# Hybrid transformer block: gated delta rule, sparse attention, gated mixing, MLP

A Trainium2 kernel in Tile, and a series of changes to it. Each change is traced through the code, then its result is given.

The kernel processes 16 meta tokens and 512 tokens through a gated delta-rule branch, a top-k attention branch, a mix of the two and an MLP. For each of eight heads, `proj_a` accumulates a projection in PSUM from split weights, and `conv` scales it by `rb`, applies a four-tap filter and a Silu. `products` turns key products and decay factors `E` into triangular blocks, which the generator `inverse` solves in steps that `advance` interleaves with the value and query heads, before the block merge and the recurrence over four token tiles. Tiles of one tag share a fixed number of slots, and the framework derives the semaphores from the recorded tile accesses, while `tc.issue_after` adds ordering edges between Exp and Silu instructions on the scalar engine.

## The inputs

The reference program's inputs, by name, type and shape:

~~~text
x: float32 [1, 512, 1024]
meta_tokens: float32 [16, 1024]
pre_mix_norm: float32 [1, 1024]
w_in: float32 [1, 1024, 8280]
conv_w: float32 [1, 4, 3072]
a_log: float32 [1, 8]
dt_bias: float32 [1, 8]
gdn_norm: float32 [1, 128]
w_branch_gdn: float32 [1, 1024, 1024]
w_branch_dsa: float32 [1, 1024, 1024]
w_out: float32 [1, 1024, 1024]
post_mix_norm: float32 [1, 1024]
pre_mlp_norm: float32 [1, 1024]
w_up: float32 [1, 1024, 4096]
w_down: float32 [1, 4096, 1024]
post_mlp_norm: float32 [1, 1024]
~~~

## The kernel

This version passes the check below. Parts that the changes do not touch are left out, as marked.

~~~python
import math
from contextlib import ExitStack
import numpy as np
import concourse.bass as bass
import concourse.tile as tile
from concourse import mybir
from concourse._compat import with_exitstack
F32 = mybir.dt.float32
F32R = mybir.dt.float32r
I32 = mybir.dt.int32
AF = mybir.ActivationFunctionType
ALU = mybir.AluOpType
AX = mybir.AxisListType
PSUM = bass.MemoryType.PSUM
DRAM = bass.MemoryType.DRAM
P = 128
D = 1024
KT = D // P
NM = 16
L = 512
T = NM + L
HT = T // 2
NH = 8
NT = L // P
DFF = 4096
EPS = 1e-6
BIG = 1e30
TOPK = 128
IDX_H = 8
IDX_D = 64
S4 = {"a": 4 * T, "b": 4 * L}
@with_exitstack
def hybrid_block(ctx: ExitStack, tc: tile.TileContext, io: dict, dbg=None):
    nc = tc.nc
    V, S, G, TE = nc.vector, nc.scalar, nc.gpsimd, nc.tensor
    def pool(name, bufs=1, stack=ctx, **kw):
        return stack.enter_context(tc.tile_pool(name=name, bufs=bufs, **kw))
    def f(ap):
        return ap.bitcast(F32)
# ... lines 40 to 49 left out
    def ptile(name, p=None):
        return (p or pp).tile([P, 512], F32, tag="ps", name=name)
    def stile(name):
        return ptile(name, sp)
    def const(name, shape, dt=F32, tag=None):
        return cst.tile(shape, dt, tag=tag or name, name=name)
    ident = const("ident", [P, P])
    G.memset(ident, 0.0)
    G.affine_select(ident, ident, pattern=[[-1, P]], compare_op=ALU.not_equal, fill=1.0, base=0, channel_multiplier=1)
    tri1 = wk.tile([P, 2, P], F32, tag="tb", name="tri1", bufs=2)
    tri, ones = tri1[:, 0, :], tri1[:, 1, :]
    one = const("one", [P, 1])
    G.memset(one, 1.0)
    G.memset(ones, 1.0)
    G.affine_select(tri, ones, pattern=[[1, P]], compare_op=ALU.is_ge, fill=0.0, base=0, channel_multiplier=-1)
    gT = const("gT", [P, KT])
    nc.sync.dma_start(gT, io["preT"])
# ... lines 67 to 72 left out
    def wload(src, n, name):
        raw = wp.tile([P, 1024], F32, tag="raw", name=f"raw_{name}", bufs=2)
        nc.sync.dma_start(raw[:, :n], src)
        hi = wp.tile([P, 1024], F32R, tag="hl", name=f"hi_{name}", bufs=5)
        lo = wp.tile([P, 1024], F32R, tag="hl", name=f"lo_{name}", bufs=5)
        S.copy(hi[:, :n], raw[:, :n])
        V.tensor_tensor(lo[:, :n], raw[:, :n], f(hi[:, :n]), ALU.subtract)
        return hi, lo
    def rsqrt(out, a, shape, tag):
        p, n = shape
        y, t, h = (wk.tile([P, 40], F32, tag=f"rs_{x}", name=f"{x}_{tag}")[:p, :n] for x in "yth")
# ... lines 84 to 86 left out
        for it in range(3):
            if n == 1:
                V.scalar_tensor_tensor(t, y, y, h, ALU.mult, ALU.mult)
            else:
                V.tensor_tensor(t, y, y, ALU.mult)
                V.tensor_tensor(t, t, h, ALU.mult)
            V.scalar_tensor_tensor(out if it == 2 else y, t, 1.5, y, ALU.add, ALU.mult)
    def negabs(out, a):
        V.tensor_scalar(out.bitcast(I32), a.bitcast(I32), -(2**31), None, ALU.bitwise_or)
    def tokcols(t):
        return (0, NM) if t == 0 else (NM + (t - 1) * P, P)
    nhi = npool.tile([P, KT, T], F32R, name="nhi")
    nlo = npool.tile([P, KT, T], F32R, name="nlo")
    rb = const("rb", [P, T])
    sqs = wk.tile([P, T], F32, tag="ca", name="sqs", bufs=2)
    xr_ = slots.tile([P, KT, T], F32, tag="s1", name="xr")
    for k in range(KT):
# ... lines 104 to 107 left out
        sq = sqs if k == 0 else wk.tile([P, T], F32, tag="ca", name=f"xsq{k}", bufs=2)
        S.activation(sq, xr, AF.Square)
        S.activation(nhi[:, k, :], xr, AF.Copy, scale=gT[:, k : k + 1])
        V.scalar_tensor_tensor(nlo[:, k, :], xr, gT[:, k : k + 1], f(nhi[:, k, :]), ALU.mult, ALU.subtract)
        if k:
            V.tensor_tensor(sqs, sqs, sq, ALU.add)
    def token_scales():
        ssn = stile("ssn")
        rn_a = const("rn_a", [P, 5])
        rn = const("rn", [P, 5])
        V.memset(rn_a, 1.0)
        for t in range(5):
            c, n = tokcols(t)
            TE.matmul(ssn[:n, t : t + 1], sqs[:, c : c + n], one, start=True, stop=True)
        V.tensor_scalar(rn_a[:, 1:5], ssn[:, 1:5], 1.0 / D, EPS, ALU.mult, ALU.add)
        V.tensor_scalar(rn_a[:NM, 0:1], ssn[:NM, 0:1], 1.0 / D, EPS, ALU.mult, ALU.add)
        rsqrt(rn, rn_a, (P, 5), "n")
        def rows():
            pb, pc = stile("pb"), stile("pc")
            for t in range(5):
                c, n = tokcols(t)
                dg = wk.tile([P, P], F32, tag="cb", name=f"dg{t}", bufs=2)
                V.tensor_scalar(dg[:n, :n], ident[:n, :n], rn[:n, t : t + 1], None, ALU.mult)
                if t:
                    TE.matmul(pb[:, c - NM : c - NM + n], ones, dg, start=True, stop=True)
                else:
                    TE.matmul(pc[:, :n], ones[:n, :], dg[:n, :n], start=True, stop=True)
            S.copy(rb[:, :NM], pc[:, :NM])
            S.copy(rb[:, NM:], pb)
        return rn, rows
    def proj_a(w, name, moving=None, m=P, full=True):
        hi, lo = w
        mh, ml, base = moving if moving is not None else (nhi, nlo, 0 if full else NM)
        parts = [(ptile(f"pa_{name}_{i}"), c, HT) for i, c in enumerate((0, HT))] if full else [(ptile(f"pa_{name}"), 0, L)]
        for pt, c, n in parts:
            for k in range(KT):
                ws, ms = slice(k * m, (k + 1) * m), slice(base + c, base + c + n)
                TE.matmul(pt[:m, :n], hi[:, ws], mh[:, k, ms], start=(k == 0), stop=False)
                TE.matmul(pt[:m, :n], hi[:, ws], ml[:, k, ms], start=False, stop=False)
                TE.matmul(pt[:m, :n], lo[:, ws], mh[:, k, ms], start=False, stop=(k == KT - 1))
        return parts
    misc = const("misc", [96, T])
    G.memset(misc[64:96, :], 0.0)
    for pt, c, n in proj_a(w_misc, "misc", m=88):
        S.copy(misc[:88, c : c + n], pt[:88, :n])
    scp = stile("scp")
    for t in range(1, 5):
        c, n = tokcols(t)
# ... lines 156 to 164 left out
    def small(name, n=5):
        return const(name, [P, n, NH])
# ... lines 167 to 184 left out
    V.scalar_tensor_tensor(gg, gg, -1.0, ea.rearrange("p (o h) -> p o h", o=1).to_broadcast([P, 5, NH]), ALU.mult, ALU.mult)
    gcp = stile("gcp")
    g4 = gg[:, 1:5, :].rearrange("p a b -> p (a b)")
    TE.matmul(gcp[:, 8:40], tri, g4, start=True, stop=True)
    TE.matmul(gcp[:NM, 0:8], tri[:NM, :NM], gg[:NM, 0, :], start=True, stop=True)
    TE.matmul(gcp[:, 48:80], ones, g4, start=True, stop=True)
    TE.matmul(gcp[:NM, 40:48], ones[:NM, :NM], gg[:NM, 0, :], start=True, stop=True)
    gc, gl = small("gc"), small("gl")
    for dst, o in ((gc, 0), (gl, 40)):
# ... lines 194 to 200 left out
    S.activation(kts, kts, AF.Exp)
    gtp = stile("gtp")
    TE.transpose(gtp[:32, 0:P], gc[:, 1:5, :].rearrange("p a b -> p (a b)"), ident)
    TE.transpose(gtp[:NH, P : P + NM], gc[:NM, 0, :], ident[:NM, :NM])
    gts = wk.tile([32, P + NM], F32, tag="cb", name="gts", bufs=2)
    V.tensor_copy(gts[:, 0:P], gtp[:32, 0:P])
    V.tensor_copy(gts[:NH, P : P + NM], gtp[:NH, P : P + NM])
    gcd = dr.tile([32, P], F32, name="gcd")
    gcdm = dr.tile([NH, NM], F32, name="gcdm")
    G.dma_start(gcd, gts[:, 0:P])
    G.dma_start(gcdm, gts[:NH, P : P + NM])
    egts = wk.tile([P, T], F32, tag="cb", name="egts", bufs=2)[:32, :P]
    last_exp = S.activation(egts, gts[:, 0:P], AF.Exp)
    egcd = dr.tile([32, P], F32, name="egcd")
    E = slots.tile([P, 32, P], F32, tag="s2", name="E")
    for h in range(NH):
        G.dma_start(E[:, 4 * h : 4 * h + 4, :], gcd.rearrange("(o j h) c -> h o j c", o=1, h=NH)[h].broadcast_to([P, NT, P]))
    G.dma_start(egcd, egts)
    zsp = cst.tile([P, 1024], F32, tag="st", name="zsp", bufs=2)[:NM]
    Em, Lmm = (zsp[:, o : o + P].rearrange("p (h s) -> p h s", s=NM) for o in (768, 896))
    G.dma_start(Em, gcdm.rearrange("(o a) b -> o a b", o=1).broadcast_to([NM, NH, NM]))
    ngc = small("ngc")
    V.tensor_scalar(ngc, gc, -1.0, None, ALU.mult)
    for h in range(NH):
        S.activation(Em[:, h, :], Em[:, h, :], AF.Abs, bias=ngc[:NM, 0, h : h + 1])
    def decay_abs(h):
        for i in range(4 * h, 4 * h + 4):
            S.activation(E[:, i, :], E[:, i, :], AF.Abs, bias=ngc[:, 1 + i % 4, h : h + 1])
    if dbg:
        dbg("misc", misc[:88]); dbg("gc", gc); dbg("beta", beta)
    silu = []
    def conv(g, c0, parts_of, out, name):
        cv = wk.tile([P, T], F32, tag="cv", name=f"cv_{name}", bufs=2)
        for pt, c, n in parts_of:
            S.copy(cv[:, c : c + n], pt[:, :n])
        V.tensor_tensor(cv, cv, rb, ALU.mult)
        y = wk.tile([P, T], F32, tag="y", name=f"cy_{name}", bufs=2)[:, : T - c0]
        S.activation(y, cv[:, c0:], AF.Copy, scale=convw[:, g, 3:4])
        for s in range(1, 4):
            o = max(c0, s)
            V.scalar_tensor_tensor(y[:, o - c0 :], cv[:, o - s : T - s], convw[:, g, 3 - s : 4 - s], y[:, o - c0 :], ALU.mult, ALU.add)
        with tc.issue_after(last_exp.ins):
            silu.append(S.activation(y if out is None else out, y, AF.Silu))
        return y
    kT = slots.tile([P, NH, T], F32, tag="s1", name="kT")
    ssk = const("ssk", [P, 2, 5, 4])
    G.memset(ssk[:, :, 0, :], 1.0)
    rk = const("rk", [P, 2, 5, 4])
    a1, a2, a3 = (small(x) for x in ("a1", "a2", "a3"))
    LD = 4 * (32 * P + 32)
    ld = [dr.tile([16, LD], F32, name=f"ld{x}") for x in range(2)]
    lam = slots.tile([P, 4096], F32, tag="s6", name="lam")
    lhs = slots.tile([P, 32, P], F32, tag="s3", name="lhs")
    lt = lam[:, 0:1024].rearrange("p (r s) -> p r s", s=32)
    XL = lam[:, 1024:3072].rearrange("p (i c) -> p i c", c=64)
    L1 = lam[:, 3072:4096].rearrange("p (i c) -> p i c", c=32)
    def keys(h):
        w = wload(io["w_k"][h], 1024, f"k{h}")
        sq = conv(8 + h, 0, proj_a(w, f"k{h}"), kT[:, h, :], f"k{h}")
        S.activation(sq, kT[:, h, :], AF.Square)
        ps = stile(f"kss{h}")
        for t in range(5):
            c, n = tokcols(t)
            TE.matmul(ps[:n, t : t + 1], sq[:, c : c + n], one, start=True, stop=True)
        x = h // 4
        S.copy(ssk[:, x, 1:5, h % 4], ps[:, 1:5])
        S.copy(ssk[:NM, x, 0, h % 4 : h % 4 + 1], ps[:NM, 0:1])
    def products(x):
        nonlocal last_exp
        h0 = 4 * x
        with tc.issue_after(silu[-1].ins):
            for h in range(h0, h0 + 4):
                e = E[:, 4 * h : 4 * h + 4, :]
                last_exp = S.activation(e, e, AF.Exp, scale=-1.0)
            if x == 0:
                last_exp = S.activation(Em, Em, AF.Exp, scale=-1.0)
        hh = slice(h0, h0 + 4)
        V.tensor_scalar(ssk[:, x], ssk[:, x], EPS, None, ALU.add)
        rsqrt(rk[:, x].rearrange("p a b -> p (a b)"), ssk[:, x].rearrange("p a b -> p (a b)"), (P, 20), f"k{x}")
        V.tensor_tensor(a2[:, :, hh], rk[:, x], beta[:, :, hh], ALU.mult)
        V.tensor_tensor(a1[:, :, hh], a2[:, :, hh], rk[:, x], ALU.mult)
        V.scalar_tensor_tensor(a3[:, :, hh], a1[:, :, hh], -1.0, egc[:, :, hh], ALU.mult, ALU.mult)
        for h in range(h0, h0 + 4):
            gp = stile(f"gp{h}")
            for j in range(NT):
                kt = kT[:, h, NM + j * P : NM + (j + 1) * P]
                TE.matmul(gp[:, j * P : (j + 1) * P], kt, kt, start=True, stop=True)
            for j in range(NT):
                V.scalar_tensor_tensor(lhs[:, 4 * h + j, :], gp[:, j * P : (j + 1) * P], a1[:, 1 + j, h : h + 1], E[:, 4 * h + j, :], ALU.mult, ALU.mult)
        ii = slice(16 * x, 16 * x + 16)
        G.dma_start(ld[x][:, : P * P].rearrange("i (c s) -> c i s", s=P), lhs[:, ii, :])
        for b in range(4):
            q = slice(64 * x + 16 * b, 64 * x + 16 * b + 16)
            G.dma_start(lt[q], ld[x].rearrange("i (b q) -> b i q", b=4)[b][:, : 32 * P].rearrange("i (r c) -> i r c", c=P)[:, :, 0:32])
        for q in range(2):
            r1, r2 = slice(64 * q, 64 * q + 32), slice(64 * q + 32, 64 * q + 64)
            G.tensor_copy(L1[r2, ii, :], lhs[r2, ii, r1])
        G.tensor_copy(XL[64:128, ii, :], lhs[64:128, ii, 0:64])
    for h in range(NH):
        keys(h)
        if h > 3:
            decay_abs(2 * h - 8)
            decay_abs(2 * h - 7)
        if h == 5:
            products(0)
    products(1)
    gpm = stile("gpm")
    for h in range(NH):
        TE.matmul(gpm[:NM, h * NM : (h + 1) * NM], kT[:, h, 0:NM], kT[:, h, 0:NM], start=True, stop=True)
    for h in range(NH):
        V.scalar_tensor_tensor(Lmm[:, h, :], gpm[:NM, h * NM : (h + 1) * NM], a1[:NM, 0, h : h + 1], Em[:, h, :], ALU.mult, ALU.mult)
    G.affine_select(E, E, pattern=[[0, 32], [1, P]], compare_op=ALU.is_ge, fill=0.0, base=0, channel_multiplier=-1)
    xd = dr.tile([2, 4, 16, 32, 32], F32, name="xd")
    yd = dr.tile([2, 4, 16, 32, 32], F32, name="yd")
    lm_ = dr.tile([NH, NM, NM], F32, name="lm_")
    ym_ = dr.tile([NH, NM, NM], F32, name="ym_")
    G.dma_start(lm_.rearrange("h r s -> r h s"), Lmm)
    def substitute(nlane, n, lt, x, tmp):
        G.memset(x, 0.0)
        G.memset(x.rearrange("p a b -> p (a b)")[:, 0 : n * n : n + 1], 1.0)
        for s in range(n - 1):
            a, b = n - 1 - s, s + 1
            tv = tmp[:, : a * b].rearrange("p (a b) -> p a b", b=b)
            V.tensor_tensor(tv, lt[:, s + 1 :, s : s + 1].to_broadcast([nlane, a, b]), x[:, s : s + 1, :b].to_broadcast([nlane, a, b]), ALU.mult)
            V.tensor_tensor(x[:, s + 1 :, :b], x[:, s + 1 :, :b], tv, ALU.subtract)
            yield
        V.tensor_copy(tmp.rearrange("p (a b) -> p a b", b=n), x.rearrange("p a b -> p b a"))
    Ym = const("Ym", [NM, NH, NM])
    Y = [slots.tile([P, S4[x]], F32, tag=f"s4{x}", name=f"Y{x}")[:, :2048].rearrange("p (i c) -> p i c", c=P) for x in "ab"]
    def inverse():
        lx, ltmp = (wk.tile([P, 1024], F32, tag="tb", name=f"sub{x}", bufs=2) for x in range(2))
        xl = lx.rearrange("p (a b) -> p a b", b=32)
# ... lines 333 to 340 left out
        for x in range(2):
            ii = slice(16 * x, 16 * x + 16)
            for b in range(4):
                r = slice(32 * b, 32 * b + 32)
                G.dma_start(Y[x][r, :, r], yd[x, b].rearrange("i s c -> s i c"))
                if b < 3:
                    G.dma_start((XL[r, ii, r] if b < 2 else L1[r, ii]), xd[x, b].rearrange("i r s -> r i s"))
        yield
        zl, zx = (zsp[:NH, o : o + 256].rearrange("p (a b) -> p a b", b=NM) for o in (0, 256))
        G.dma_start(zl, lm_)
        zt = zsp[:NH, 512:768]
        yield from substitute(NH, NM, zl, zx, zt)
        G.dma_start(ym_.rearrange("h s c -> h (s c)"), zt)
        G.dma_start(Ym, ym_.rearrange("h s c -> s h c"))
    inv = inverse()
    def advance(n):
        for _ in range(n):
            next(inv, None)
    vb = slots.tile([P, 32, P], F32, tag="s5", name="vb")
    vbm = cst.tile([NM, NH, P], F32, tag="st", name="vbm", bufs=2)
    for h in range(NH):
        w = wload(io["w_v"][h], 1024, f"v{h}")
        vT = conv(16 + h, 0, proj_a(w, f"v{h}"), None, f"v{h}")
        advance(3)
        ps, pm = stile(f"vtp{h}"), stile(f"vtm{h}")
        for j in range(NT):
            TE.transpose(ps[:, j * P : (j + 1) * P], vT[:, NM + j * P : NM + (j + 1) * P], ident)
        TE.transpose(pm[:NM, 0:P], vT[:, 0:NM], ident)
        for j in range(NT):
            S.mul(vb[:, 4 * h + j, :], ps[:, j * P : (j + 1) * P], a2[:, 1 + j, h : h + 1])
        S.mul(vbm[:, h, :], pm[:NM, 0:P], a2[:NM, 0, h : h + 1])
    qT = slots.tile([P, NH, L], F32, tag="s3", name="qT")
    ssq = const("ssq", [P, NT, NH])
    for h in range(NH):
        w = wload(io["w_q"][h], 1024, f"q{h}")
        q = qT[:, h, :]
        sq = conv(h, NM, proj_a(w, f"q{h}"), q, f"q{h}")
        S.activation(sq, q, AF.Square)
        ps = stile(f"qss{h}")
        for j in range(NT):
            TE.matmul(ps[:, j : j + 1], sq[:, j * P : (j + 1) * P], one, start=True, stop=True)
        S.copy(ssq[:, :, h], ps[:, 0:NT])
        pa = stile(f"qk{h}")
        for j in range(NT):
            c = j * P
            TE.matmul(pa[:, c : c + P], kT[:, h, NM + c : NM + c + P], q[:, c : c + P], start=True, stop=True)
        e = E[:, 4 * h : 4 * h + 4, :]
        V.tensor_tensor(e, pa.rearrange("p (j c) -> p j c", c=P), e, ALU.mult)
        ex = wk.tile([P, L], F32, tag="cc", name=f"qex{h}", bufs=2)
# ... lines 390 to 398 left out
    Mt = wk.tile([P, 1024], F32, tag="tb", name="Mt", bufs=2)
    for half in range(2):
        pm, py = stile(f"pm{half}"), stile(f"py{half}")
        for q in range(2):
            r1, r2 = slice(64 * q, 64 * q + 32), slice(64 * q + 32, 64 * q + 64)
            for i in range(16):
                e = half * 16 + i
                TE.matmul(pm[r1, 32 * i : 32 * i + 32], L1[r2, e, :], Y[half][r2, i, r2], start=True, stop=True)
        for q in range(2):
            r1 = slice(64 * q, 64 * q + 32)
            S.copy(Mt[r1, half * 512 : half * 512 + 512], pm[r1, :])
        for q in range(2):
            r1 = slice(64 * q, 64 * q + 32)
            for i in range(16):
                e = half * 16 + i
                TE.matmul(py[r1, 32 * i : 32 * i + 32], (L1 if q else XL)[r1, e, 0:32], Mt[r1, 32 * e : 32 * e + 32], start=True, stop=True)
        for q in range(2):
            r1, r2 = slice(64 * q, 64 * q + 32), slice(64 * q + 32, 64 * q + 64)
            S.mul(Y[half][r1, :, r2], py[r1, :].rearrange("p (a b) -> p a b", b=32), -1.0)
        V.transpose(XL[32:64, half * 16 : half * 16 + 16, 0:32], Y[half][0:32, :, 32:64])
    for qd in range(4):
        pm, py = stile(f"pm2{qd}"), stile(f"py2{qd}")
        M2 = wk.tile([64, 512], F32, tag="tb", name=f"M2{qd}", bufs=2)
        for i in range(8):
            e = qd * 8 + i
            TE.matmul(pm[:64, 64 * i : 64 * i + 64], XL[64:128, e, :], Y[e // 16][64:128, e % 16, 64:128], start=True, stop=True)
        S.copy(M2[:, :512], pm[:64, :])
        for i in range(8):
            e = qd * 8 + i
            TE.matmul(py[:64, 64 * i : 64 * i + 64], XL[0:64, e, :], M2[:, 64 * i : 64 * i + 64], start=True, stop=True)
        S.mul(Y[qd // 2][0:64, qd % 2 * 8 : qd % 2 * 8 + 8, 64:128], py[:64, :].rearrange("p (a b) -> p a b", b=64), -1.0)
    if dbg:
        pass
    def proj_b(src, name, lhs, evac, tiles=range(NT)):
        ws = [wload(src[c], 1024, f"{name}{c}") for c in range(2)]
        for t in tiles:
            pt = ptile(f"pb_{name}{t}")[:, :256]
            for k in range(KT):
                lh, ll = lhs(k, t)
                whi, wlo = (a[:, (k % 4) * 256 : (k % 4) * 256 + 256] for a in ws[k // 4])
                TE.matmul(pt, lh, whi, start=(k == 0), stop=False)
                TE.matmul(pt, lh, wlo, start=False, stop=False)
                TE.matmul(pt, ll, whi, start=False, stop=(k == KT - 1))
            evac(pt, t)
    gnh = const("gnh", [P, P])
    G.dma_start(gnh, io["gdn_norm"].broadcast_to([P, P]))
    zn = slots.tile([P, NT, D], F32, tag="s6", name="zn")
    for hf in range(4):
        def z_evac(pt, t, hf=hf):
            zg = wk.tile([P, T], F32, tag="y", name=f"zg{hf}{t}", bufs=2)[:, :256]
            S.activation(zg, pt, AF.Silu, scale=rn[:, 1 + t : 2 + t])
            V.tensor_tensor(
                zn[:, t, hf * 256 : hf * 256 + 256].rearrange("p (a b) -> p a b", b=P), zg.rearrange("p (a b) -> p a b", b=P),
                gnh.rearrange("p (o b) -> p o b", o=1).to_broadcast([P, 2, P]), ALU.mult,
            )
        proj_b(io["w_z"][hf], f"z{hf}", lambda k, t: (nhi[:, k, NM + t * P : NM + (t + 1) * P], nlo[:, k, NM + t * P : NM + (t + 1) * P]), z_evac)
    def ktok(cols, n, col, h0, name):
        ps = stile(f"ktp{name}")
        for i in range(4):
            TE.transpose(ps[:n, i * P : (i + 1) * P], kT[:, h0 + i, cols], ident)
        kt = wk.tile([P, 512], F32, tag="cc", name=f"kt{name}", bufs=2)[:n].rearrange("p (a b) -> p a b", b=P)
        V.tensor_tensor(kt, ps[:n].rearrange("p (a b) -> p a b", b=P), kts[:n, col, h0 : h0 + 4].rearrange("p (a o) -> p a o", o=1).to_broadcast([n, 4, P]), ALU.mult)
        return kt
    def hs(i):
        return slice(i * P, (i + 1) * P)
    def recurrence():
        st = cst.tile([P, NH, P], F32, tag="st", name="st_m", bufs=2)
        grp = (0, 4)
        kt = [ktok(slice(0, NM), NM, 0, h0, f"m{h0}") for h0 in grp]
        for a, h0 in enumerate(grp):
            pw, pu = stile(f"pwm{h0}"), stile(f"pum{h0}")
            for i in range(4):
                TE.matmul(pw[:NM, hs(i)], Ym[:, h0 + i, :], vbm[:, h0 + i, :], start=True, stop=True)
            wsb = wk.tile([P, 512], F32, tag="cb", name=f"wm{h0}", bufs=2)[:NM]
            S.copy(wsb, pw[:NM, :])
            for i in range(4):
                TE.matmul(pu[:, hs(i)], kt[a][:, i, :], wsb[:, hs(i)], start=True, stop=True)
            S.copy(st[:, h0 : h0 + 4, :].rearrange("p a b -> p (a b)"), pu)
        for j in range(NT):
            last = j == NT - 1
            c = slice(NM + j * P, NM + (j + 1) * P)
            st2 = None if last else cst.tile([P, NH, P], F32, tag="st", name=f"st_{j}", bufs=2)
            sso = wk.tile([P, NH], F32, tag="sso", name=f"sso{j}", bufs=2)
            osb = wk.tile([P, NH, P], F32, tag="tb", name=f"osb{j}", bufs=2)
            pk, R, pw, wsb, kt = {}, {}, {}, {}, {}
            for h0 in grp:
                pk[h0] = stile(f"pk{j}{h0}")
                for i in range(4):
                    TE.matmul(pk[h0][:, hs(i)], kT[:, h0 + i, c], st[:, h0 + i, :], start=True, stop=True)
            for h0 in grp:
                R[h0] = wk.tile([P, 512], F32, tag="ca", name=f"R{j}{h0}", bufs=2)
# ... lines 490 to 492 left out
            for h0 in grp:
                pw[h0] = stile(f"pw{j}{h0}")
                for i in range(4):
                    TE.matmul(pw[h0][:, hs(i)], Y[h0 // 4][:, 4 * i + j, :], R[h0][:, hs(i)], start=True, stop=True)
                wsb[h0] = wk.tile([P, 512], F32, tag="cb", name=f"w{j}{h0}", bufs=2)
                S.copy(wsb[h0], pw[h0])
            if not last:
                kt = [ktok(c, P, 1 + j, h0, f"{j}{h0}") for h0 in grp]
                for a, h0 in enumerate(grp):
                    pu = stile(f"pu{j}{h0}")
                    for i in range(4):
                        TE.matmul(pu[:, hs(i)], kt[a][:, i, :], wsb[h0][:, hs(i)], start=True, stop=True)
                    for i in range(4):
                        h = h0 + i
                        V.scalar_tensor_tensor(st2[:, h, :], st[:, h, :], egl[:, 1 + j, h : h + 1], pu[:, hs(i)], ALU.mult, ALU.add)
            for h0 in grp:
                po = stile(f"po{j}{h0}")
                for i in range(4):
                    h = h0 + i
                    mm = TE.matmul(po[:, hs(i)], qT[:, h, j * P : (j + 1) * P], st[:, h, :], start=True, stop=False)
                    if i:
                        tc.keep_in_program_order(mm)
                    TE.matmul(po[:, hs(i)], E[:, 4 * h + j, :], wsb[h0][:, hs(i)], start=False, stop=True)
                S.copy(osb[:, h0 : h0 + 4, :].rearrange("p a b -> p (a b)"), po)
                sq = R[h0]
                S.activation(sq, po, AF.Square)
                V.tensor_reduce(sso[:, h0 : h0 + 4], sq.rearrange("p (a b) -> p a b", b=P), AX.X, ALU.add)
            st = st2
            V.tensor_tensor(sso, sso, rqq[:, j, :], ALU.mult)
            V.tensor_scalar(sso, sso, EPS, None, ALU.add)
            ro = wk.tile([P, NH], F32, tag="ro", name=f"ro{j}", bufs=2)
# ... lines 524 to 532 left out
    def split(hi, lo, src):
        S.copy(hi, src)
        V.tensor_tensor(lo, src, f(hi), ALU.subtract)
    yhi = slots.tile([P, NH, L], F32R, tag="s1", name="yhi")
    ylo = slots.tile([P, NH, L], F32R, tag="s2", name="ylo")
    for h in range(NH):
        ps = stile(f"yt{h}")
        for j in range(NT):
            TE.transpose(ps[:, j * P : (j + 1) * P], zn[:, j, h * P : (h + 1) * P], ident)
        split(yhi[:, h, :], ylo[:, h, :], ps)
    def rope_tables(name):
        tb = wk.tile([P, 2, T], F32, tag="tb", name=f"tb_{name}", bufs=2)
        nc.sync.dma_start(tb, io[name])
        for i in range(2):
            V.tensor_tensor(tb[:, i, :], tb[:, i, :], rb, ALU.mult)
        return tb
    def rope(parts, tb, half, base, out, name, np_=P):
        for pt, c, n in parts:
            u = wk.tile([P, T], F32, tag="y", name=f"ru_{name}{c}", bufs=2)
            b = base + c
            for s in range(0, np_, half):
                d = s ^ half
                S.copy(u[d : d + half, :n], pt[s : s + half, :n])
            V.tensor_tensor(u[:np_, :n], u[:np_, :n], tb[:np_, 1, b : b + n], ALU.mult)
            o = out[:np_, c : c + n]
            V.tensor_tensor(o, pt[:np_, :n], tb[:np_, 0, b : b + n], ALU.mult)
            V.tensor_tensor(o, o, u[:np_, :n], ALU.add)
    tbi = rope_tables("rope_i")
    ik = cst.tile([P, 2, T], F32R, tag="st", name="ik", bufs=2)
    ikr = wk.tile([P, T], F32, tag="cv", name="ikr", bufs=2)
# ... lines 563 to 567 left out
    iq = slots.tile([P, 2, 4, L], F32R, tag="s3", name="iq")
    for m in range(4):
        w = wload(io["w_iq"][m], 1024, f"iq{m}")
        r = wk.tile([P, T], F32, tag="cv", name=f"iqr{m}", bufs=2)[:, :L]
        rope(proj_a(w, f"iq{m}", full=False), tbi, 32, NM, r, f"iq{m}")
        split(iq[:, 0, m, :], iq[:, 1, m, :], r)
    wi = small("wi", NT)
# ... lines 575 to 577 left out
    ak = slots.tile([P, S4["a"]], F32R, tag="s4a", name="ak").rearrange("p (x g t) -> p x g t", x=2, g=2)
    mask = slots.tile([P, S4["b"]], F32, tag="s4b", name="mask")[:, : sum(nks)]
    for i in range(NT):
        nk = nks[i]
        parts = [(0, nk)] if nk <= 512 else [(0, nk // 2), (nk // 2, nk // 2)]
        acc = mask[:, offs[i] : offs[i] + nk]
        for h in range(IDX_H):
# ... lines 585 to 587 left out
            r = wk.tile([P, T], F32, tag="ca", name=f"ir{i}{h}", bufs=2)[:, :nk]
            for o, n in parts:
                ps = stile(f"is{i}{h}{o}")
                TE.matmul(ps[:, :n], iq[rows, 0, m, qs], ik[rows, 0, o : o + n], start=True, stop=False)
                TE.matmul(ps[:, :n], iq[rows, 0, m, qs], ik[rows, 1, o : o + n], start=False, stop=False)
                TE.matmul(ps[:, :n], iq[rows, 1, m, qs], ik[rows, 0, o : o + n], start=False, stop=True)
                S.activation(r[:, o : o + n], ps[:, :n], AF.Relu)
            if h == 0:
                V.tensor_scalar(acc, r, wi[:, i, 0:1], None, ALU.mult)
            else:
                V.scalar_tensor_tensor(acc, r, wi[:, i, h : h + 1], acc, ALU.mult, ALU.add)
        if dbg:
# ... lines 600 to 602 left out
    def gate(wname, m, out):
        w = wload(io[wname][m], 1024, f"{wname}{m}")
        ((pt, _, _),) = proj_a(w, f"{wname}{m}", full=False)
        V.tensor_tensor(out, pt, rb[:, NM:], ALU.mult)
        S.activation(out, out, AF.Tanh, scale=0.5)
    mg = slots.tile([P, KT, L], F32, tag="s5", name="mg")
    for m in range(KT):
        sg = wk.tile([P, T], F32, tag="cv", name=f"sga{m}", bufs=2)[:, :L]
# ... lines 611 to 617 left out
    av = [cst.tile([P, 5, 256], F32R, tag="st", name=f"av{x}", bufs=2) for x in range(2)]
    for g in range(2):
        w = wload(io["w_ak"][g], 1024, f"ak{g}")
        r = wk.tile([P, T], F32, tag="cv", name=f"akr{g}", bufs=2)
        rope(proj_a(w, f"ak{g}"), tba, 64, 0, r, f"ak{g}")
        split(ak[:, 0, g, :], ak[:, 1, g, :], r)
    for g in range(2):
        w = wload(io["w_av"][g], 1024, f"av{g}")
        vT = wk.tile([P, T], F32, tag="cv", name=f"avT{g}", bufs=2)
# ... lines 627 to 636 left out
    def queries(g):
        a = slots.tile([P, 2, 4, L], F32R, tag=("s6", "s3")[g], name=f"aq{g}")
        aq.append(a)
        for r_ in range(4):
            w = wload(io["w_aq"][4 * g + r_], 1024, f"aq{g}{r_}")
            r = wk.tile([P, T], F32, tag="cv", name=f"aqr{g}{r_}", bufs=2)[:, :L]
            rope(proj_a(w, f"aq{g}{r_}", full=False), tba, 64, NM, r, f"aq{g}{r_}")
            split(a[:, 0, r_, :], a[:, 1, r_, :], r)
    queries(0)
    for i in range(NT):
        nk = nks[i]
        mk = mask[:, offs[i] : offs[i] + nk]
        m8 = wk.tile([P, 8], F32, tag="m8", name=f"m8{i}", bufs=2)
        if i == 0:
            rev = wk.tile([P, 512], F32, tag="cc", name="rev", bufs=2)[:, :nk]
# ... lines 652 to 666 left out
    lms = slots.tile([P, 2, 4, T], F32, tag="s1", name="lms")
    scale = float(P) ** -0.5
    def softmax(g, i):
# ... lines 670 to 674 left out
        mx = wk.tile([P, 3, 4], F32, tag="mx", name=f"mx{i}{g}", bufs=2)
# ... lines 676 to 688 left out
        nm, sm, rs = (wk.tile([P, 4], F32, tag=x, name=f"{x}{i}{g}", bufs=2) for x in ("nm", "sm", "rs"))
# ... lines 690 to 696 left out
    def values(g, i, lm):
# ... lines 698 to 701 left out
        for t in range(ntile):
# ... lines 703 to 706 left out
            ph = wk.tile([P, 512], F32R, tag="ca", name=f"ph{i}{g}{t}", bufs=2)
            pl = wk.tile([P, 512], F32R, tag="cb", name=f"pl{i}{g}{t}", bufs=2)
# ... lines 709 to 724 left out
    sgb = slots.tile([P, KT, L], F32, tag="s2", name="sgb")
# ... lines 726 to 733 left out
    mhi = slots.tile([P, KT, L], F32R, tag="s1", name="mhi")
    mlo_ = [slots.tile([P, S4[x]], F32R, tag=f"s4{x}", name=f"mlo{x}")[:, :2048].rearrange("p (k t) -> p k t", t=L) for x in "ab"]
    mlo = [mlo_[k // 4][:, k % 4, :] for k in range(KT)]
    for m in range(KT):
# ... lines 738 to 746 left out
        tm = wk.tile([P, T], F32, tag="y", name=f"tm{m}", bufs=2)[:, :L]
# ... lines 748 to 750 left out
    h2 = slots.tile([P, NT, D], F32, tag="s3", name="h2")
    n2h = mp.tile([P, KT, L], F32R, name="n2h")
    n2l = mp.tile([P, KT, L], F32R, name="n2l")
    gx = slots.tile([P, 4, D], F32, tag="s5", name="gx")
# ... lines 755 to 757 left out
    xs = slots.tile([P, NT, D], F32, tag="s6", name="xs")
    nc.sync.dma_start(xs, io["x"].rearrange("(t p) d -> p t d", p=P))
    ss2 = const("ss2", [P, NT, 4])
    def rms(out, a, t, sc_, name):
        v = wk.tile([P, 1], F32, tag="rv", name=f"rv_{name}", bufs=2)
        if a.shape[-1] > 1:
            V.reduce_sum(v, a, axis=AX.X)
            a = v
        V.tensor_scalar(v, a, sc_, EPS, ALU.mult, ALU.add)
        rsqrt(out, v, (P, 1), name)
    def mix_done(t):
        r1 = wk.tile([P, 1], F32, tag="r1", name=f"r1{t}", bufs=2)
# ... lines 770 to 774 left out
        s1 = wk.tile([P, 1], F32, tag="s1", name=f"s1{t}", bufs=2)
        S.activation(n2, h, AF.Square, accum_out=s1)
        r2 = wk.tile([P, 1], F32, tag="r2", name=f"r2{t}", bufs=2)
# ... lines 778 to 785 left out
    for n in range(8):
        half, hf = n // 4, n % 4
        def o_evac(pt, t, hf=hf):
            cs = slice(hf * 256, hf * 256 + 256)
            V.tensor_tensor(h2[:, t, cs], pt, gpost[:, cs], ALU.mult)
            jk = wk.tile([P, T], F32, tag="ca", name=f"jk{hf}{t}", bufs=2)[:, :256]
            S.activation(jk, pt, AF.Square, accum_out=ss2[:, t, hf : hf + 1])
            if hf == 3:
                mix_done(t)
# ... lines 795 to 800 left out
    gfin = wk.tile([P, D], F32, tag="tb", name="gfin", bufs=2)
    G.dma_start(gfin, io["post_mlp_norm"].broadcast_to([P, D]))
    acc_ = [slots.tile([P, S4[x]], F32, tag=f"s4{x}", name=f"macc{x}")[:, :2048].rearrange("p (t d) -> p t d", d=D) for x in "ab"]
    acc = [acc_[t // 2][:, t % 2, :] for t in range(NT)]
    ss3 = const("ss3", [P, NT, 4])
    NG = DFF // 1024
    us = {}
    def up_tile(g, i, c0, n):
# ... lines 809 to 818 left out
        r = wk.tile([P, T], F32, tag="cv", name=f"r{nm}", bufs=2)[:, :n]
        S.activation(r, pt, AF.Relu)
        u = wk.tile([P, T], F32, tag="y", name=f"u{nm}", bufs=2)[:, :n]
        V.tensor_tensor(u, r, r, ALU.mult)
        split(uh[:, i, ms], ul[:, i, ms], u)
    def up(g):
        uh = slots.tile([P, 8, L], F32R, tag=("s2", "s6")[g % 2], name=f"uh{g}")
        ul = slots.tile([P, 8, L], F32R, tag=("s1", "s5")[g % 2], name=f"ul{g}")
        us[g] = (uh, ul)
        first = 4 if g == 0 else 0
        for c0 in (0, 256):
            for i in range(first):
                up_tile(g, i, c0, 256)
        for i in range(first, 8):
            up_tile(g, i, 0, L)
    def down(g):
        uh, ul = us[g]
        last = g == NG - 1
        def d_evac(pt, t, hf):
# ... lines 838 to 845 left out
            jk = wk.tile([P, T], F32, tag="ca", name=f"jd{hf}{t}", bufs=2)[:, :256]
            S.activation(jk, a, AF.Square, accum_out=ss3[:, t, hf : hf + 1])
            V.tensor_tensor(a, a, gfin[:, cs], ALU.mult)
            if hf == 3:
                r3 = wk.tile([P, 1], F32, tag="r1", name=f"r3{t}", bufs=2)
# ... lines 851 to 869 left out
def layout(x, meta_tokens, pre_mix_norm, w_in, conv_w, a_log, dt_bias, gdn_norm, w_branch_gdn, w_branch_dsa, w_out,
           post_mix_norm, pre_mlp_norm, w_up, w_down, post_mlp_norm):
    def cols(w, c0, n, width=P):
        k = w.shape[0] // P
        a = np.asarray(w)[:, c0 : c0 + n * width].reshape(k, P, n, width)
        return a.transpose(2, 1, 0, 3).reshape(n, P, k * width)
# ... lines 876 to 886 left out
    def rows(w):
        a = np.asarray(w).reshape(-1, 2, 4, P, 4, 256)
        return a.transpose(0, 4, 1, 3, 2, 5).reshape(-1, 4, 2, P, 1024)
    def table(dim):
        e = (-(np.arange(0, dim, 2, dtype=np.float32)) / np.float32(dim)).astype(np.float64)
        inv = (10000.0**e).astype(np.float32)
        ang = np.arange(T, dtype=np.float32)[None, :] * inv[:, None]
        c, s = np.cos(ang), np.sin(ang)
        r = P // dim
        return np.stack([np.tile(np.concatenate([c, c]), (r, 1)), np.tile(np.concatenate([-s, s]), (r, 1))], axis=1).astype(np.float32)
# ... lines 897 to 906 left out
OUT = "out"
def kernel(**inputs):
    import concourse.bacc as bacc
    from concourse.bass_utils import run_bass_kernel_spmd
    arrays = layout(**inputs)
    nc = bacc.Bacc("TRN2", target_bir_lowering=False, num_devices=1)
    io = {k: nc.dram_tensor(k, a.shape, mybir.dt.from_np(a.dtype), kind="ExternalInput").ap() for k, a in arrays.items()}
    io[OUT] = nc.dram_tensor(OUT, (L, D), F32, kind="ExternalOutput").ap()
    with tile.TileContext(nc) as tc:
        hybrid_block(tc, io)
    r = run_bass_kernel_spmd(nc, [arrays], core_ids=[0])
    return r.results[0][OUT].reshape(1, L, D)
~~~

## The check

Each version is built for the chip and then run in the instruction-level simulator with its race detector on. The run must end, and the outputs must be finite and agree with the reference within bounds. A version can fail by a data race (a PSUM bank conflict among them), a semaphore race, a deadlock, NaN or inf, wrong values, a read of memory that it has not written, or a refusal by the build. The simulator fills memory that was never written with NaN and refuses most reads of bytes that still belong to an earlier tile. Tile gives a tile its slot at its first write; tiles of one tag take their slots in the order in which the code first writes them, while other ready work may be reordered; a deadlock over slots is found when the kernel is built.

## Change 1, to the kernel above

~~~diff
--- before.py
+++ after.py
@@ -229,12 +229,16 @@
     if dbg:
         dbg("misc", misc[:88]); dbg("gc", gc); dbg("beta", beta)
     silu = []
-    def conv(g, c0, parts_of, out, name):
-        cv = wk.tile([P, T], F32, tag="cv", name=f"cv_{name}", bufs=2)
+    def conv(g, c0, parts_of, out, name, wide=False):
+        if wide:
+            both = wk.tile([P, 2, T], F32, tag="tb", name=f"cb_{name}", bufs=2)
+            cv, y = both[:, 0, :], both[:, 1, : T - c0]
+        else:
+            cv = wk.tile([P, T], F32, tag="cv", name=f"cv_{name}", bufs=2)
+            y = wk.tile([P, T], F32, tag="y", name=f"cy_{name}", bufs=2)[:, : T - c0]
         for pt, c, n in parts_of:
             S.copy(cv[:, c : c + n], pt[:, :n])
         V.tensor_tensor(cv, cv, rb, ALU.mult)
-        y = wk.tile([P, T], F32, tag="y", name=f"cy_{name}", bufs=2)[:, : T - c0]
         S.activation(y, cv[:, c0:], AF.Copy, scale=convw[:, g, 3:4])
         for s in range(1, 4):
             o = max(c0, s)
@@ -256,7 +260,7 @@
     L1 = lam[:, 3072:4096].rearrange("p (i c) -> p i c", c=32)
     def keys(h):
         w = wload(io["w_k"][h], 1024, f"k{h}")
-        sq = conv(8 + h, 0, proj_a(w, f"k{h}"), kT[:, h, :], f"k{h}")
+        sq = conv(8 + h, 0, proj_a(w, f"k{h}"), kT[:, h, :], f"k{h}", wide=h % 4 > 1)
         S.activation(sq, kT[:, h, :], AF.Square)
         ps = stile(f"kss{h}")
         for t in range(5):
@@ -301,20 +305,17 @@
         if h > 3:
             decay_abs(2 * h - 8)
             decay_abs(2 * h - 7)
-        if h == 5:
-            products(0)
-    products(1)
-    gpm = stile("gpm")
-    for h in range(NH):
-        TE.matmul(gpm[:NM, h * NM : (h + 1) * NM], kT[:, h, 0:NM], kT[:, h, 0:NM], start=True, stop=True)
-    for h in range(NH):
-        V.scalar_tensor_tensor(Lmm[:, h, :], gpm[:NM, h * NM : (h + 1) * NM], a1[:NM, 0, h : h + 1], Em[:, h, :], ALU.mult, ALU.mult)
-    G.affine_select(E, E, pattern=[[0, 32], [1, P]], compare_op=ALU.is_ge, fill=0.0, base=0, channel_multiplier=-1)
+    products(0)
+    def products_lead():
+        gpm = stile("gpm")
+        for h in range(NH):
+            TE.matmul(gpm[:NM, h * NM : (h + 1) * NM], kT[:, h, 0:NM], kT[:, h, 0:NM], start=True, stop=True)
+        for h in range(NH):
+            V.scalar_tensor_tensor(Lmm[:, h, :], gpm[:NM, h * NM : (h + 1) * NM], a1[:NM, 0, h : h + 1], Em[:, h, :], ALU.mult, ALU.mult)
     xd = dr.tile([2, 4, 16, 32, 32], F32, name="xd")
     yd = dr.tile([2, 4, 16, 32, 32], F32, name="yd")
     lm_ = dr.tile([NH, NM, NM], F32, name="lm_")
     ym_ = dr.tile([NH, NM, NM], F32, name="ym_")
-    G.dma_start(lm_.rearrange("h r s -> r h s"), Lmm)
     def substitute(nlane, n, lt, x, tmp):
         G.memset(x, 0.0)
         G.memset(x.rearrange("p a b -> p (a b)")[:, 0 : n * n : n + 1], 1.0)
@@ -361,6 +362,11 @@
     for h in range(NH):
         w = wload(io["w_v"][h], 1024, f"v{h}")
         vT = conv(16 + h, 0, proj_a(w, f"v{h}"), None, f"v{h}")
+        if h == 0:
+            products(1)
+            products_lead()
+            G.dma_start(lm_.rearrange("h r s -> r h s"), Lmm)
+            G.affine_select(E, E, pattern=[[0, 32], [1, P]], compare_op=ALU.is_ge, fill=0.0, base=0, channel_multiplier=-1)
         advance(3)
         ps, pm = stile(f"vtp{h}"), stile(f"vtm{h}")
         for j in range(NT):
~~~

The change gives `conv` a `wide` option that puts `cv` and `y` in one `tb` tile for four key heads, and moves `products(0)`, `products(1)`, the `Lmm` work and the `affine_select` on `E` later. Two things are to be checked: whether the two `tb` slots are free whenever `both`, `lx` and `ltmp` are first written, and whether `lt`, `Lmm` and `a2` are written before `inverse` and the value heads read them.

Tag `tb` has `bufs=2`, and `[P, 2, T]` takes 4224 bytes per partition, a shape that `rope_tables` already gives this tag. First writes come in the order `tri1`, `both` for heads 2, 3, 6 and 7, then `lx` and `ltmp`, which `inverse` allocates only when `advance(3)` first runs it. `tri1` is read by the `gcp` matmuls and by `rows`, which makes the `rb` that `conv` needs. Each `both` is last read by its own head's `TE.matmul(ps[:n, t : t + 1], sq[:, c : c + n], one, start=True, stop=True)`. No reader waits for a later `tb` tile, so a slot comes free for each.

`products(0)` fills `lt` partitions 0–63 and `a2` heads 0–3; `products(1)` fills partitions 64–127 and heads 4–7. `products_lead` then writes all 128 `Lmm` columns, and the DMA to `lm_` follows. All of this precedes `advance(3)` and the first `S.mul`. `affine_select` comes after both calls, so each Exp sees unmasked `E`. The `issue_after` edges all run from earlier to later code, so they form no circle, and every input is ready.

Verdict: it passes the check.

Result: the version passed the check.

## Change 2, on top of change 1

~~~diff
--- before.py
+++ after.py
@@ -260,7 +260,7 @@
     L1 = lam[:, 3072:4096].rearrange("p (i c) -> p i c", c=32)
     def keys(h):
         w = wload(io["w_k"][h], 1024, f"k{h}")
-        sq = conv(8 + h, 0, proj_a(w, f"k{h}"), kT[:, h, :], f"k{h}", wide=h % 4 > 1)
+        sq = conv(8 + h, 0, proj_a(w, f"k{h}"), kT[:, h, :], f"k{h}")
         S.activation(sq, kT[:, h, :], AF.Square)
         ps = stile(f"kss{h}")
         for t in range(5):
~~~

The change drops the `wide` argument from the `conv` call in `keys`, so every key head takes `cv` and `y` from their own tags. Two things are to be checked: whether each `cv` and `y` tile is last read before its slot passes to a later head, and whether `products(1)`, placed after the first value head's `conv`, needs nothing that holds those slots.

With `wide` left False, head h takes one `cv` and one `y` tile, each of a tag with `bufs=2`, so head h + 2 needs the slots of head h. The last reader of `cv` is the `s = 3` step of `V.scalar_tensor_tensor`. In `keys`, `y` comes back as `sq`: Silu reads it into `kT`, Square overwrites it, and the five `kss` matmuls read it last. These readers use only head h's own data, `convw`, `kT`, `one` and a PSUM tile. Both slots are therefore released without anything from head h + 2.

The first value head is the ninth `conv`, so it needs the slots of key head 6. Its `y` is `vT`, which stays held until its transposes, which the code places after `products(1)`, `products_lead()` and `advance(3)`. `products(1)` reads `kT`, `ssk`, `beta`, `egc` and `E`, takes PSUM tiles through `stile`, and calls `rsqrt`, whose tiles have tags `rs_y`, `rs_t` and `rs_h`. None is `cv` or `y`. Its Exps follow `silu[-1]`, the first value head's Silu, which is already traced. No slot or edge closes a circle.

Verdict: it passes the check.

Result: the version passed the check.

## Change 3, to the kernel above

~~~diff
--- before.py
+++ after.py
@@ -229,12 +229,16 @@
     if dbg:
         dbg("misc", misc[:88]); dbg("gc", gc); dbg("beta", beta)
     silu = []
-    def conv(g, c0, parts_of, out, name):
-        cv = wk.tile([P, T], F32, tag="cv", name=f"cv_{name}", bufs=2)
+    def conv(g, c0, parts_of, out, name, wide=False):
+        if wide:
+            both = wk.tile([P, 2, T], F32, tag="tb", name=f"cb_{name}", bufs=2)
+            cv, y = both[:, 0, :], both[:, 1, : T - c0]
+        else:
+            cv = wk.tile([P, T], F32, tag="cv", name=f"cv_{name}", bufs=2)
+            y = wk.tile([P, T], F32, tag="y", name=f"cy_{name}", bufs=2)[:, : T - c0]
         for pt, c, n in parts_of:
             S.copy(cv[:, c : c + n], pt[:, :n])
         V.tensor_tensor(cv, cv, rb, ALU.mult)
-        y = wk.tile([P, T], F32, tag="y", name=f"cy_{name}", bufs=2)[:, : T - c0]
         S.activation(y, cv[:, c0:], AF.Copy, scale=convw[:, g, 3:4])
         for s in range(1, 4):
             o = max(c0, s)
@@ -361,6 +365,9 @@
     for h in range(NH):
         w = wload(io["w_v"][h], 1024, f"v{h}")
         vT = conv(16 + h, 0, proj_a(w, f"v{h}"), None, f"v{h}")
+        if h == 0:
+            products(1)
+            G.affine_select(E, E, pattern=[[0, 32], [1, P]], compare_op=ALU.is_ge, fill=0.0, base=0, channel_multiplier=-1)
         advance(3)
         ps, pm = stile(f"vtp{h}"), stile(f"vtm{h}")
         for j in range(NT):
~~~

The change adds a `wide` branch to `conv` that no call selects, and adds a `products(1)` call and an `affine_select` on `E` after the first value head's `conv`. Two things are to be checked: whether `E` and `ssk` hold at each `products(1)` call the inputs that it expects, and whether `lhs`, `lt`, `XL` and `L1` hold the intended values when `inverse` and the merge steps read them.

The first `products(1)`, after the key loop, finds `E` of heads 4–7 as absolute differences d from `decay_abs` and makes them exp(-d). `affine_select` then keeps column ≥ partition and writes 0 where partition > column. The added call comes after that. By the Trainium skill's page "ScalarE: Activation LUTs" an ACTIVATE computes func(scale * in + bias), so `S.activation(e, e, AF.Exp, scale=-1.0)` now gives exp(-exp(-d)) on the kept side and exp(0) = 1 on the zeroed side. `ssk[:, 1]` merely gains `EPS` = 1e-6 a second time. `E` is the input that does not hold.

The same call rewrites `lhs` for entries 16–31 as `gp` times `a1` times this `E`, then `ld[1]`, `lt` partitions 64–127, `L1` and `XL`. `substitute` uses `lt[:, s + 1 :, s : s + 1]`, strictly below the diagonal, where the decay factor is now 1. This happens before `advance(3)` first runs `inverse`.

The added `affine_select` clears the lower side again, but the query loop multiplies by exp(-exp(-d)), 0.37 on the diagonal instead of 1. Heads 4–7 carry wrong inverses and wrong attention weights into the output.

Verdict: it gives wrong values.

Result: the version gave wrong values.

~~~text
output 0 (1, 512, 1024): relative error 6.612e-01 (under 2e-2 is asked for); farthest at (0, 93, 666): 36.16691589355469 for -30.633914947509766
~~~

## Change 4, on top of change 1

~~~diff
--- before.py
+++ after.py
@@ -316,6 +316,7 @@
     yd = dr.tile([2, 4, 16, 32, 32], F32, name="yd")
     lm_ = dr.tile([NH, NM, NM], F32, name="lm_")
     ym_ = dr.tile([NH, NM, NM], F32, name="ym_")
+    G.dma_start(lm_.rearrange("h r s -> r h s"), Lmm)
     def substitute(nlane, n, lt, x, tmp):
         G.memset(x, 0.0)
         G.memset(x.rearrange("p a b -> p (a b)")[:, 0 : n * n : n + 1], 1.0)
~~~

The change adds a DMA from `Lmm` to `lm_` just after the DRAM tiles are declared, and keeps the later one in the value loop. Two things are to be checked: whether the columns of `zsp` that `Lmm` views have been written before each DMA reads them, and whether `lm_` holds the final `Lmm` when the DMA into `zl` reads it.

`Em` views columns 768–895 of `zsp` and `Lmm` views columns 896–1023, both on 16 partitions. The tile's first write is `G.dma_start(Em, gcdm.rearrange("(o a) b -> o a b", o=1).broadcast_to([NM, NH, NM]))`, which leaves the `Lmm` columns untouched. They are written by `V.scalar_tensor_tensor(Lmm[:, h, :], ...)` in `products_lead`, and that `def` runs nothing until the value loop calls it at `h == 0`. The added DMA is traced before that loop. With no earlier write to those columns it has no producer to wait for; the vector writes must instead wait for its read. It reads 16 × 128 = 2048 elements of `zsp` that nothing has written, which the check refuses.

For `lm_`, the retained DMA comes after `products_lead` and covers the same 2048 elements, ordered behind the first because both write `lm_`. `G.dma_start(zl, lm_)` lies in `inverse`, which first runs at the `advance(3)` below, so `zl` would receive the final `Lmm`. The retained DMA would overwrite what the added one stored; only the check's rule on unwritten memory is broken.

Verdict: it reads memory that it has not written, or goes out of bounds.

Result: the version read memory that it had not written, or went out of bounds.

~~~text
RuntimeError: Attempt to read data for sbuf tensor zsp_333 (id: 54) accessed memory that's uninitialized
~~~

## Change 5, to the kernel above

~~~diff
--- before.py
+++ after.py
@@ -229,8 +229,13 @@
     if dbg:
         dbg("misc", misc[:88]); dbg("gc", gc); dbg("beta", beta)
     silu = []
-    def conv(g, c0, parts_of, out, name):
-        cv = wk.tile([P, T], F32, tag="cv", name=f"cv_{name}", bufs=2)
+    def conv(g, c0, parts_of, out, name, wide=False):
+        if wide:
+            both = wk.tile([P, 2, T], F32, tag="tb", name=f"cb_{name}", bufs=2)
+            cv, y = both[:, 0, :], both[:, 1, : T - c0]
+        else:
+            cv = wk.tile([P, T], F32, tag="cv", name=f"cv_{name}", bufs=2)
+            y = wk.tile([P, T], F32, tag="y", name=f"cy_{name}", bufs=2)[:, : T - c0]
         for pt, c, n in parts_of:
             S.copy(cv[:, c : c + n], pt[:, :n])
         V.tensor_tensor(cv, cv, rb, ALU.mult)
@@ -256,7 +261,7 @@
     L1 = lam[:, 3072:4096].rearrange("p (i c) -> p i c", c=32)
     def keys(h):
         w = wload(io["w_k"][h], 1024, f"k{h}")
-        sq = conv(8 + h, 0, proj_a(w, f"k{h}"), kT[:, h, :], f"k{h}")
+        sq = conv(8 + h, 0, proj_a(w, f"k{h}"), kT[:, h, :], f"k{h}", wide=h % 4 > 1)
         S.activation(sq, kT[:, h, :], AF.Square)
         ps = stile(f"kss{h}")
         for t in range(5):
~~~

The change gives `conv` a `wide` option, used for four key heads, and keeps the later line that assigns `y` a tile of tag `y` on both paths. Two things are to be checked: whether a `y` tile or a half of `both` that is never written leaves slots and reads in order, and whether the `tb` slots are free when `both`, `lx` and `ltmp` are first written.

The line `y = wk.tile([P, T], F32, tag="y", name=f"cy_{name}", bufs=2)[:, : T - c0]` runs on both paths before `S.activation(y, cv[:, c0:], AF.Copy, scale=convw[:, g, 3:4])`, the first use of `y`. On the narrow path an earlier `y` tile is dropped with no access. A slot is given at the first write, so that tile takes none of the two. On the wide path `both[:, 1, : T - c0]` is dropped likewise: no instruction reads or writes that half. Every read of `y` thus falls on the later tile, which Copy fills over all `T - c0` columns.

Tag `tb` has two slots and sees first writes by `tri1`, `both` of heads 2, 3, 6 and 7, then `lx` and `ltmp`. `tri1` is read by the `gcp` matmuls and by `rows`, ahead of `conv`. Each `both` is last read through `cv` by the `s = 3` step of its own filter. `lx` and `ltmp` come when `advance(3)` first runs `inverse`, after the key loop. No release depends on a later `tb` tile, so each first write finds a slot.

Verdict: it passes the check.

Result: the version passed the check.

## Change 6, on top of change 5

~~~diff
--- before.py
+++ after.py
@@ -239,7 +239,6 @@
         for pt, c, n in parts_of:
             S.copy(cv[:, c : c + n], pt[:, :n])
         V.tensor_tensor(cv, cv, rb, ALU.mult)
-        y = wk.tile([P, T], F32, tag="y", name=f"cy_{name}", bufs=2)[:, : T - c0]
         S.activation(y, cv[:, c0:], AF.Copy, scale=convw[:, g, 3:4])
         for s in range(1, 4):
             o = max(c0, s)
@@ -261,7 +260,7 @@
     L1 = lam[:, 3072:4096].rearrange("p (i c) -> p i c", c=32)
     def keys(h):
         w = wload(io["w_k"][h], 1024, f"k{h}")
-        sq = conv(8 + h, 0, proj_a(w, f"k{h}"), kT[:, h, :], f"k{h}", wide=h % 4 > 1)
+        sq = conv(8 + h, 0, proj_a(w, f"k{h}"), kT[:, h, :], f"k{h}")
         S.activation(sq, kT[:, h, :], AF.Square)
         ps = stile(f"kss{h}")
         for t in range(5):
~~~

The change removes the second assignment of `y` in `conv` and the `wide` argument in `keys`, so all heads take the branch that allocates `cv` and `y` together. Two things are to be checked: whether `y` has the right width and is written before it is read on that branch, and whether calling `tile()` for `y` before `cv` is filled leaves the order of first writes sound.

`wide` is now False at every call, so `y` is `[:, : T - c0]` of a tile 528 columns wide: 528 columns for keys and values with `c0 = 0`, 512 for queries with `c0 = 16`. The Copy reads `cv[:, c0:]`, the same count, and writes every column of `y`. Each tap then reads `cv[:, o - s : T - s]` into `y[:, o - c0 :]`, both `T - o` columns wide, with `o = max(c0, s)`. Silu and the caller come after the taps. The width fits and no column is read unwritten.

The `tile()` call for `y` now precedes the `S.copy` into `cv`, but a slot is given at the first write. The first write of `cv` is that `S.copy`, and the first write of `y` is still the Copy, which depends on `cv` after the multiply by `rb`. Per head each tag has one tile, so heads enter `cv` and `y` in code order, two slots each. The `s = 3` tap ends the use of `cv`; the head's matmuls or transposes end that of `y`. Neither needs a later head's tile, so the order closes no circle.

Verdict: it passes the check.

Result: the version passed the check.

## Change 7, on top of change 1

~~~diff
--- before.py
+++ after.py
@@ -239,6 +239,7 @@
         for pt, c, n in parts_of:
             S.copy(cv[:, c : c + n], pt[:, :n])
         V.tensor_tensor(cv, cv, rb, ALU.mult)
+        y = wk.tile([P, T], F32, tag="y", name=f"cy_{name}", bufs=2)[:, : T - c0]
         S.activation(y, cv[:, c0:], AF.Copy, scale=convw[:, g, 3:4])
         for s in range(1, 4):
             o = max(c0, s)
~~~

The change puts back, after the multiply by `rb` in `conv`, a line that assigns `y` a new tile of tag `y` on both paths. Two things are to be checked: whether every later use in `conv` and `keys` reaches the newly assigned `y`, and whether the `y` tiles or half of `both` thereby left unwritten hold no slot that a later tile of tags `y` or `tb` needs.

The restored line stands before `S.activation(y, cv[:, c0:], AF.Copy, scale=convw[:, g, 3:4])`, the first instruction to touch `y`. The Copy, the three taps, the Silu and `return y` all follow it and use the new binding. `keys` receives that tile as `sq`, writes Square into it and feeds it to the `kss` matmuls; the value heads receive it as `vT`. Its `T - c0` columns are all filled by the Copy. No use reaches the earlier binding.

On the narrow path the earlier `y` tile is never written, and since a slot is given at the first write it occupies none. On the wide path the unused half belongs to `both`, whose slot is taken by the `S.copy` into `cv` and released after the `s = 3` tap. Tag `tb` then runs `tri1`, four `both` tiles, `lx`, `ltmp`, and no reader of one waits for a later one. Tag `y` has one written tile per head in two slots. The first value head's `vT` stays held across `products(1)`, whose `rsqrt` tiles are tagged `rs_y`, `rs_t` and `rs_h`, so its transposes can run and release it.

Verdict: it passes the check.

Result: the version passed the check.
